# A change to a kernel

A Trainium2 kernel in raw Bass. Each change is traced through the code before it is run; then its result is given, and at the end why.

## The inputs

From the reference program:

~~~python
D_MODEL = 2048
BATCH = 1
SEQ = 256
DEPTH = 1
N_DIFF_HEADS = 8
DIFF_QK_DIM = 64
DIFF_V_DIM = 2 * DIFF_QK_DIM
N_DSA_HEADS = 8
DSA_HEAD_DIM = 128
N_IDX_HEADS = 16
IDX_DIM = 64
INDEX_TOPK = 256
D_FF = ((8 * D_MODEL // 3 + 255) // 256) * 256
ROPE_THETA = 500000.0
ROPE_FRACTION = 4
Q_BLOCK = 128
ADA_CHUNKS = 6
RMS_EPS = 1e-6
DIFF_Q = N_DIFF_HEADS * 2 * DIFF_QK_DIM
DIFF_K = N_DIFF_HEADS * 2 * DIFF_QK_DIM
DIFF_V = N_DIFF_HEADS * DIFF_V_DIM
DSA_Q = N_DSA_HEADS * DSA_HEAD_DIM
DSA_K = DSA_HEAD_DIM
DSA_V = DSA_HEAD_DIM
IDX_Q = N_IDX_HEADS * IDX_DIM
IDX_K = IDX_DIM
IDX_W = N_IDX_HEADS
PROJ_SIZES = (DIFF_Q, DIFF_K, DIFF_V, DSA_Q, DSA_K, DSA_V, IDX_Q, IDX_K, IDX_W)
PROJ_TOTAL = sum(PROJ_SIZES)
MIX_WIDTH = DIFF_V + N_DSA_HEADS * DSA_HEAD_DIM
GRID_W = 64
N_META = 16
EPS = 1e-6
NEG_INF = -1e30
NA_HEADS = 8
NA_HEAD_DIM = 128
NA_WIN_ROWS = 8
NA_WIN_COLS = 16
NA_COL_BLOCK = 16
NA_KEY_COLS = NA_COL_BLOCK + NA_WIN_COLS
MLA_HEADS = 8
MLA_Q_RANK = 512
def setup_inputs(seed=0):
    out = dict(first_inputs(seed))
    for name, value in second_inputs(seed + 1).items():
        if name != "x":
            out[name + "_2"] = value
    return out
def setup_inputs(seed=0):
    import zlib
    import numpy as np
    out = dict(_drawn_inputs(seed))
    spreads = {}
    factors = {'g_ffn_post': 3.429,
     'lambda_q1': 8.0,
     'na_q_g_2': 3.783,
     'na_k_g_2': 3.006,
     'na_meta_bias_2': 11.905,
     'mla_cq_g_2': 4.405,
     'mla_q_g_2': 4.319,
     'mla_k_g_2': 4.763,
     'conv_b_2': 30.433,
     'na_rpb_2': 5.655,
     'na_out_g_2': 2.758,
     'mla_out_g_2': 2.79,
     'ffn_norm_g_2': 4.083}
    for name, (base, spread) in spreads.items():
        noise = np.random.default_rng([zlib.crc32(name.encode()), seed]).standard_normal(out[name].shape)
        drawn = base * np.exp(spread * noise) if base else spread * noise
        out[name] = __import__('jax').numpy.asarray(drawn.astype(out[name].dtype))
    for name, factor in factors.items():
        out[name] = (out[name] * factor).astype(out[name].dtype)
    return out
~~~

## The kernel

This version passes the check below. Parts that the changes do not touch are left out, as marked.

~~~python
import math
from collections import deque
from contextlib import ExitStack
import numpy as np
import concourse.bass as bass
from concourse import mybir
P = 128
F32 = mybir.dt.float32
F32R = mybir.dt.float32r
I32 = mybir.dt.int32
ALU = mybir.AluOpType
ACT = mybir.ActivationFunctionType
# ... lines 13 to 15 left out
KD = D // P
FF = 5632
NM = 16
L = T + NM
# ... lines 20 to 26 left out
CHUNK_W = 512
# ... lines 28 to 59 left out
CON2, NCON2 = {}, 0
for _n, _w in [("rot_mla", P), ("dup_pe", P), ("dup_pe_rot", P), ("sel", 15), ("sel2", 15), ("pe8", 8),
               ("cols", 64), ("cos", L), ("sin", L)]:
    CON2[_n] = NCON2
    NCON2 += _w
def rotation(pairs):
    r = np.zeros((P, P), np.float32)
    for lo, hi in pairs:
        r[lo, hi] = -1.0
        r[hi, lo] = 1.0
    return r
def shape_constants():
    ident = np.eye(P, dtype=np.float32)
# ... lines 73 to 81 left out
    con0 = np.concatenate([ident, np.ones((P, P), np.float32), f64, f128], axis=1)
# ... lines 83 to 93 left out
    sel = np.zeros((2, P, 15), np.float32)
    sel[0, :, 7] = sel[1, :64, 7] = sel[1, 64:, 8] = 1.0
    pe8 = np.zeros((P, 8), np.float32)
    pe8[64:] = 1.0
# ... lines 98 to 104 left out
    con2 = np.concatenate([rm.T, dpe.T, (rm @ dpe).T, *sel, pe8, cols,
                           np.cos(ang).astype(np.float32), np.sin(ang).astype(np.float32)], axis=1)
    return [np.ascontiguousarray(a, dtype=np.float32) for a in (con0, con1, con2)]
# ... lines 108 to 112 left out
class Queues:
    ENGINES = ("sync", "scalar", "vector", "tensor", "gpsimd")
    def __init__(self, nc, ctx):
        self.nc, self.ctx = nc, ctx
        self.items = {e: [] for e in self.ENGINES}
        self.sems, self.count, self.owner = {}, {}, {}
        self.clock, self.ends, self.loads = dict.fromkeys(self.ENGINES, 0.0), {}, deque()
    def put(self, engine, fn, after, sig, by, price=0.3):
        after = [t for t in after if t is not None]
        if sig is not None:
# ... lines 123 to 129 left out
        if engine == "sync":
            self.loads.append((after, price, sig))
        elif fn:
# ... lines 133 to 135 left out
            if sig is not None:
                self.ends[sig].append((self.count[sig], start + price + (2.0 if by > 1 else SEMAPHORE[engine])))
        self.items[engine].append((fn, after, sig, by))
        return (sig, self.count[sig]) if sig is not None else None
    def end(self, token):
        sig, v = token
        while sig not in self.ends or not self.ends[sig] or self.ends[sig][-1][0] < v:
# ... lines 143 to 150 left out
            if s is not None:
                n = self.ends[s][-1][0] if self.ends[s] else 0
                self.ends[s].append((n + 16, self.clock["sync"] + 2.0))
        return self.known(token)
    def known(self, token):
        sig, v = token
# ... lines 157 to 159 left out
        lo, hi = 0, len(ends) - 1
        while lo < hi:
            mid = (lo + hi) // 2
            if ends[mid][0] < v:
                lo = mid + 1
            else:
                hi = mid
        return ends[lo][1]
    def pe(self, fn, after=(), sig=None, price=0.1):
        return self.put("tensor", fn, after, sig, 1, price)
    def act(self, fn, after=(), sig=None, price=0.3):
        return self.put("scalar", fn, after, sig, 1, price)
    def dve(self, fn, after=(), sig=None, price=0.3):
        return self.put("vector", fn, after, sig, 1, price)
    def pool(self, fn, after=(), sig=None):
        return self.put("gpsimd", fn, after, sig, 1)
    def dma(self, out, src, after=(), sig=None):
        return self.put("sync", lambda e: e.dma_start(out, src), after, sig, 16, 128 * 4 * width(out) / 3.6e5)
    def emit(self):
        with self.nc.Block() as block:
            for name in self.ENGINES:
                place = {"sync": block.sync, "scalar": block.scalar, "vector": block.vector,
                         "tensor": block.tensor, "gpsimd": block.gpsimd}[name]
                def body(engine, name=name):
                    seen = {}
                    for fn, after, sig, by in self.items[name]:
# ... lines 186 to 189 left out
                        if fn is None:
                            continue
                        ins = fn(engine)
                        if sig is not None:
                            ins.then_inc(self.sems[sig], by)
                place(body)
class Group:
    def __init__(self, w, kts, cols, tiles, moving, n, evac, before=None, native=(), moving32=None, later=None, gap=GAP, rows=CHUNK_K):
        self.w, self.kts, self.cols, self.tiles = w, kts, cols, tiles
        self.moving, self.n, self.evac, self.before = moving, n, evac, before
        self.native, self.moving32, self.later, self.gap, self.rows = native, moving32, later, gap, rows
# ... lines 201 to 205 left out
def build(nc, io, out_dram):
    with ExitStack() as ctx:
        q = Queues(nc, ctx)
        pe, act, dve, pool, dma = q.pe, q.act, q.dve, q.pool, q.dma
        BASE, BYTES = 16512, 212800
# ... lines 211 to 214 left out
            def new(self, name, shape, dt=F32):
                t = nc.alloc_sbuf_tensor_at(name, shape, dt, offset=self.off)
                self.off += size(shape)
                assert self.off <= BASE + BYTES, (name, self.off - BASE - BYTES)
                return t
        def alias(name, off, shape, dt=F32):
            return nc.alloc_sbuf_tensor_at(name, shape, dt, offset=off)
        R = Region(BASE)
        X = R.new("X", [P, KD, NQ2])
        AH = R.new("AH", [P, KD, L], F32R)
        MIX = alias("MIX", R.off, [P, KD, L])
        AL = R.new("AL", [P, KD, L], F32R)
        raw_off = R.off
        R.off += SLOTS * CHUNK_B
        con0 = R.new("con0", [P, 258])
        vec = R.new("vec", [P, NVEC])
        mod = R.new("mod", [P, 96])
        fold = R.new("fold", [P, 96])
        csil = R.new("csil", [P, 16])
        small = R.new("small", [P, 208])
        MB = R.new("MB", [P, 8, NM])
        rsA = R.new("rsA", [P, L])
        rsB = R.new("rsB", [P, L])
        con2 = alias("con2", R.off, [P, NCON2])
        RCK = alias("RCK", R.off + size([P, NCON2]), [P, L])
        rb = Region(R.off + size([P, NCON2]) + 4 * L)
        KPE2 = rb.new("KPE2", [P, L])
        QM, QRM = [rb.new(n, [P, 64]) for n in ("QM", "QRM")]
        PM, PMN = rb.new("PM", [P, 3, 8]), rb.new("PMN", [P, 4])
        MBR = rb.new("MBR", [P, 2, NM])
        assert rb.off - R.off <= 4 * NCON1 + 16 * T
        con1 = R.new("con1", [P, NCON1])
        rope1 = R.new("rope1", [P, 4, T])
        acc_off = R.off
        acc = [R.new(f"acc{i}", [P, 2, CHUNK_W]) for i in range(2)]
        rb = Region(acc_off)
        BIAS = [rb.new(f"BIAS{i}", [P, 2, L]) for i in range(3)]
# ... lines 252 to 257 stand in the diff
        slot_off = [raw_off + s * CHUNK_B for s in range(SLOTS)] + [BASE + BYTES - CHUNK_B * (s + 1) for s in range(2)] + [sqr_off]
        raw, whi, wlo = [], [], []
        def slot_at(off):
            for parts, name, dt in ((raw, "raw", F32), (whi, "whi", F32R), (wlo, "wlo", F32R)):
                parts.append(alias(f"{name}{len(parts)}", off, [P, CHUNK_K, CHUNK_W], dt))
            return len(raw) - 1
        for o in slot_off:
            slot_at(o)
        def part(parts, slot, k, w):
            return parts[slot][:, :, :].rearrange("p k n -> p (k n)")[:, 0:k * w].rearrange("p (k n) -> p k n", n=w)
        side_off = R.off
        R.off += SIDE
        p_off = R.off
        ident = con0[:, 0:P]
        ones = con0[:, P:2 * P]
        ps = [ctx.enter_context(nc.psum_tensor(f"ps{b}", [P, 512], F32)) for b in range(8)]
        free = [[] for _ in range(8)]
# ... lines 275 to 280 left out
        def c2(name, w=P):
            return con2[:, CON2[name]:CON2[name] + w]
        def cost(o, factor=1.0, fixed=0.07):
            return fixed + width(o) / 960 * factor
        def mul(o, a, b, after=(), sig="dve_seq"):
            return dve(lambda e: e.tensor_tensor(o, a, b, ALU.mult), after, sig, cost(o))
        def add(o, a, b, after=(), sig="dve_seq"):
            return dve(lambda e: e.tensor_tensor(o, a, b, ALU.add), after, sig, cost(o))
        def sub(o, a, b, after=(), sig="dve_seq"):
            return dve(lambda e: e.tensor_tensor(o, a, b, ALU.subtract), after, sig, cost(o))
        def vcopy(o, a, after=(), sig="dve_seq"):
            return dve(lambda e: e.tensor_copy(o, a), after, sig, cost(o))
        def zero(o, after=(), sig="dve_seq"):
            return dve(lambda e: e.memset(o, 0.0), after, sig, cost(o))
        def ts(o, a, s1, op0, s2=None, op1=None, after=(), sig="dve_seq"):
            if s2 is None:
                return dve(lambda e: e.tensor_scalar(o, a, s1, None, op0), after, sig, cost(o, 0.5))
            return dve(lambda e: e.tensor_scalar(o, a, s1, s2, op0, op1), after, sig, cost(o, 0.5))
        def stt(o, a, s, op0, b, op1, after=(), sig="dve_seq"):
            return dve(lambda e: e.scalar_tensor_tensor(out=o, in0=a, scalar=s, in1=b, op0=op0, op1=op1), after, sig,
                       cost(o, 1.0, 0.13))
        def add_max(o, a, b, mx, after=(), sig="dve_seq"):
            return dve(lambda e: e.tensor_tensor_reduce(out=o, in0=a, in1=b, scale=1.0, scalar=TAKEN, op0=ALU.add,
                                                        op1=ALU.max, accum_out=mx), after, sig, cost(o))
        def recip(o, a, after=(), sig="dve_seq"):
            return dve(lambda e: e.reciprocal(o, a), after, sig, cost(o))
        def acopy(o, a, after=(), sig="act_seq", scale=1.0):
            return act(lambda e: e.activation(o, a, ACT.Copy, scale=scale), after, sig, cost(o, 0.83))
        table = [None]
        def afn(o, a, f, after=(), sig="act_seq", **kw):
            load = 0.0
            if f in TABLES and TABLES[f] != table[0]:
                table[0], load = TABLES[f], 1.28
            return act(lambda e: e.activation(o, a, f, **kw), after, sig, cost(o, 0.83, 0.1) + load)
        def mm(o, l, r, start=True, stop=True, after=(), sig=None, shared=False):
            return pe(lambda e: e.matmul(o, l, r, start=start, stop=stop, skip_group_check=shared), after, sig,
                      max(width(o) / 2400 + 0.0025 if l.dtype == F32R else width(o) / 600, 0.1))
        def tr(o, a, k=P, after=(), sig=None):
            return pe(lambda e: e.transpose(o, a, con0[0:k, 0:k]), after, sig, 0.107)
        bias_dram = nc.dram_tensor("na_bias", (8, 2, P, T), F32, kind="Internal").ap()
# ... lines 321 to 331 left out
        def open_slots(slots, new):
            last = [c for c in plan if c["kind"] == "mm"][-1]
            for slot in new:
                slots.append(slot)
                user[slot], taken[slot] = last["release"], at["slot"]
        def place(c, release):
            c["slot"], c["free"] = take(ring, release)
            c["release"] = release
            if c["kind"] == "mm" and not c["native"]:
                c["hi"], c["hi_free"] = take(hi_ring, release)
            c["at"] = len(plan)
            plan.append(c)
        def feed_dma(c):
            if c["kind"] == "ada":
                for r in range(c["k"]):
                    c["land"] = dma(ada_part(c)[:, r, :, :], c["src"][:, r, :, :], [c["free"]], f"land{c['slot']}")
                return
            for src, o, w, k in c["src"]:
                c["land"] = dma(part(raw, c["slot"], k, c["width"])[:, :, o:o + w], src, [c["free"]], f"land{c['slot']}")
        def feed_conv(c):
            if c["kind"] == "ada":
                adas.append(c)
# ... lines 354 to 358 left out
            r, h = part(raw, c["slot"], k, w), part(whi, c["hi"], k, w)
            t = acopy(h, r, [c["land"], c["hi_free"]], "w_hi")
            los.append((c, part(wlo, c["slot"], k, w), r, h, t))
# ... lines 362 to 364 left out
        def feed_los(n=None):
            while los and (n is None or los[0][0]["at"] <= n + AHEAD or ripe(when("vector", los[0][-1], backlog=IDLE))):
                convert_lo()
        def convert_lo():
            c, lo, r, h, t = los.popleft()
            c["ready"] = sub(lo, r, h.bitcast(F32), [t], "w_lo")
        def feed_dmas(end):
            while at["dma"] < min(len(plan), end):
                feed_dma(plan[at["dma"]])
                at["dma"] += 1
        def feed(n):
            feed_los(n)
            feed_dmas(n + len(raw))
            while at["conv"] < len(plan) and at["conv"] <= n + 2 * AHEAD:
# ... lines 379 to 382 left out
        def plan_mm(group, i):
            kts = group.kts[i * group.rows:(i + 1) * group.rows]
            k = len(kts)
            at["mm"] += 1
            src, o = [], 0
            for lo, hi in group.cols:
                src.append((group.w[:, kts[0]:kts[0] + k, lo:hi], o, hi - lo, k))
                o += hi - lo
            place({"kind": "mm", "group": group, "native": i in group.native, "kts": kts, "k": k, "src": src, "width": o, "first": i == 0,
                   "last": (i + 1) * group.rows >= len(group.kts)}, ("mm_chunk", at["mm"]))
        def chunks_of(group):
            return (len(group.kts) + group.rows - 1) // group.rows
# ... lines 395 to 402 left out
        def plan_ada(t, n, far, k):
            at["ada"] += 1
            rows = CHUNK_W // (n * P)
            src = w_ada.rearrange("p k (s c) -> p k s c", c=far * P)[:, k:k + rows, t // far:t // far + 2, t % far * P:(t % far + n) * P]
            place({"kind": "ada", "t": t, "n": n, "far": far, "k0": k, "k": rows, "src": src}, ("ada_chunk", at["ada"]))
        def ada_part(c):
            return raw[c["slot"]][:, :, :].rearrange("p k n -> p (k n)").rearrange("p (k i n) -> p k i n", i=2, n=c["n"] * P)
        tok = {}
# ... lines 411 to 413 left out
        step = {"now": 0, "last": -9, "units": 0, "quarter": 0}
# ... lines 415 to 417 left out
        def when(engine, *toks, banks=(), backlog=BACKLOG):
            return engine, [t for t in toks if t], banks, backlog
        def ripe(cond):
# ... lines 421 to 425 left out
            at_ = now[0]
            if engine != "tensor":
                if q.clock[engine] > at_ + backlog:
                    return False
                at_ = max(at_, q.clock[engine])
            return all(q.end(t) <= at_ + SLACK for t in toks + [t for b in banks for t in free[b] if t])
        lane_cond = [None] * 4
        def spawn(gen, lane=None):
            if lane is None:
                lane = turn[0] % 2
                turn[0] += 1
            lanes[lane].append(gen(lane))
        def lane_step(ln, force=False):
            if not lanes[ln] or not (force or ripe(lane_cond[ln])):
                return False
            try:
                r = next(lanes[ln][0])
                lane_cond[ln] = None if r == "wait" else r
                return r != "wait"
# ... lines 445 to 448 left out
        def unit(keys, gen):
            waiting.append((keys, gen))
        def pipe_step(gap, force=False):
# ... lines 452 to 461 left out
            if waiting and ahead >= 2 and step["now"] - step["last"] >= gap and all(k in tok for k in waiting[0][0]):
                u = {"gen": waiting.popleft()[1](step["units"]), "steps": 1}
                step["units"] += 1
                step["last"] = step["now"]
                moved = True
                u["cond"] = next(u["gen"], "end")
                if u["cond"] != "end":
                    active.append(u)
# ... lines 470 to 477 left out
        def drain():
            while any(lanes) or waiting or active:
                assert pump(), "side tasks wait for one another"
        def need(*keys):
            while any(k not in tok for k in keys):
                yield "wait"
        def wait_for(*keys):
            while any(k not in tok for k in keys):
                assert pump(), keys
        def take_m(*toks):
            yield when("tensor", *toks)
            while True:
# ... lines 490 to 494 left out
                yield "wait"
        def pipe_banks():
            m_banks[:] = [M_BANK]
            while any(m_busy[b] for b in (S_BANK, T_BANK, O_BANK)):
# ... lines 499 to 503 left out
        def side(quarter, gap):
# ... lines 505 to 507 left out
            while adas and (len(adas) > ADA_LIMIT or ripe(when("vector", adas[0]["land"]))):
# ... lines 509 to 512 left out
        def run_mm(c):
# ... lines 514 to 524 left out
            for j, (kk, i) in enumerate(order):
# ... lines 526 to 530 left out
                last = c["last"] and kk == c["k"] - 1
# ... lines 532 to 651 left out
        def rsqrt_steps(dst, total, n, bufs, after, sig="rstd", addend=None, m=None, read=None):
            v, r, t = bufs
            if addend is None:
                tv = ts(v, total, 1.0 / n, ALU.mult, EPS, ALU.add, after, "rs_v")
            else:
                tv = stt(v, total, 1.0 / n, ALU.mult, addend, ALU.add, after, "rs_v")
            if m is not None:
                give_m(m, tv)
            if read:
                read(tv)
            tl = afn(r, v, ACT.Ln, [tv])
            te = afn(r, r, ACT.Exp, [tl], "rs_e", scale=-0.5)
            yield when("vector", te)
            a = mul(t, r, r, [te])
            b = stt(t, t, -0.5, ALU.mult, v, ALU.mult, [a])
            return stt(dst, t, 1.5, ALU.add, r, ALU.mult, [b], sig)
        def t3(w):
            return [tmp[:, j, 0:w] for j in range(3)]
        def sum_squares(src_of, ready_of, count, width, step, dst, n, key, also=()):
            def gen(lane):
                while evac_due[O_BANK]:
                    yield "wait"
# ... lines 674 to 691 left out
                def read(tv):
# ... lines 693 to 696 left out
        def add_squares(src_of, ready_of, count, width, dst, n, key, also=(), direct=0, backlog=BACKLOG):
            def gen(lane):
# ... lines 699 to 710 left out
                while evac_due[O_BANK]:
                    yield "wait"
# ... lines 713 to 724 left out
                def read(tv):
# ... lines 726 to 733 left out
        t_con0 = dma(con0[:, :], io["con0"], [], "ld_con0")
# ... lines 735 to 917 left out
        def index_scores(lane):
            yield from need("iw", "ikz", *[("iq", j) for j in range(8)])
            relu = [we, ws]
            for qt in range(2):
# ... lines 922 to 924 left out
                made, read = {}, {}
# ... lines 926 to 947 left out
                for r in range(8):
                    src, dst = (cur, other) if r % 2 == 0 else (other, cur)
# ... lines 950 to 1036 left out
        def dsa_unit(h, qt):
            def gen(u):
# ... lines 1039 to 1061 left out
                hi, lo = B2H[:, h, qt * P:(qt + 1) * P], B2L[:, h, qt * P:(qt + 1) * P]
# ... lines 1063 to 1081 left out
        def first_group(cols, tiles, evac, native=range(8)):
# ... lines 1083 to 1119 left out
        for t, n, chunks in ((0, 4, ()), (4, 4, (0, 1)), (8, 4, (2, 3)), (12, 2, (4,)), (14, 2, (5, 6))):
            due, count = [(g, i) for i in chunks for g in first], KD * n // 4
            for a in range(count):
                plan_ada(t, n, 16, a * 4 // n)
                while due and len(due) * max(count - LAG, 1) > (count - 1 - a) * len(chunks) * len(first):
# ... lines 1125 to 1133 left out
        def ada_among(n, group):
            chunks, done = chunks_of(group), [0, 0]
            def between():
                done[0] += 1
                while done[1] < n * done[0] // chunks:
# ... lines 1139 to 1144 left out
        for h0 in (0, 4):
# ... lines 1146 to 1148 left out
            for h in range(h0, h0 + 4):
                for qt in range(2):
                    unit([("sq", h), "sk", "sv", ("selb", 1)], dsa_unit(h, qt))
# ... lines 1152 to 1154 left out
        written = [[("dk", 0)], [], [("dv", 0), ("dv", 1)], [("sq", 0)], [("dq", 1)], [("dk", 1)], [], [("sq", 1)]]
# ... lines 1156 to 1168 left out
        def evac_o1(c):
            def evac(i, acc_, done):
                tok["mix1", 4 * c + i] = acopy(MIX[:, 4 * c + i, 0:T], acc_[:, 0:T], [done], "mix1")
# ... lines 1172 to 1190 left out
        while rest_ada:
# ... lines 1192 to 1211 left out
        def residual_tiles(Y, width, rs, ga, gs, name, key, after):
            t, t2 = {}, {}
            for k in range(KD + 2):
# ... lines 1215 to 1217 left out
                if 0 < k <= KD:
                    j = k - 1
                    tok[name, j] = stt(X[:, j, 0:T], Y[:, j, 0:width], ga[:, j:j + 1], ALU.mult, X[:, j, 0:T], ALU.add, [t[j]], name)
                    t2[j] = acopy(AH[:, j, 0:T], X[:, j, 0:T], [tok[name, j]], "m_hi", scale=gs[:, j:j + 1])
# ... lines 1222 to 1227 left out
        def x1_columns():
            tok["ga"] = mul(ga, mod[:, 32:48], vn("g_attn_post", 0, 16), [tok[m] for m in mods(32, 80)])
            tok["gsf"] = stt(gsf, mod[:, 64:80], 1.0, ALU.add, vn("g_ffn_pre", 0, 16), ALU.mult)
            for j in (T, T + 1):
                t = acopy(AH[:, :, j], mod[:, 48:64], [tok["mod", 63]], "m_hi")
                sub(AL[:, :, j], mod[:, 48:64], AH[:, :, j].bitcast(F32), [t], "m_lo")
        def x1_tiles(lane):
# ... lines 1235 to 1238 left out
            tok["con2"] = dma(con2[:, :], io["con2"], [tok["x1", KD - 1]], "ld_con2")
# ... lines 1240 to 1245 left out
        def gate_unit1(i, acc_, done, bank):
# ... lines 1247 to 1250 left out
            tok["sg", i] = afn(SG[:, i, :], G[:, i, 0:T], ACT.Silu, [t, u, tok.get(("sgf", i))], "gate_s", bias=sc(i))
# ... lines 1252 to 1261 left out
        def hidden_parts(part, w, n, a, t):
            yield
            t = acopy(CH[:, n, :], a, [t, down_end[part]], "act_hi")
            yield
            tok["act", w, n] = tok["fa", n % 2] = sub(CL[:, n, :], a, CH[:, n, :].bitcast(F32), [t], "act_lo")
# ... lines 1267 to 1291 left out
        def evac_down1(part, c):
            def evac(i, acc_, done):
                n = 4 * c + i
                if part == 0:
                    tok["ff1", n] = acopy(FFB[:, n, :], acc_[:, 0:T], [done], "ff1")
# ... lines 1297 to 1302 left out
        def meta_tokens(lane):
            mg = tmp[:, 0, 0:T].rearrange("p (k t) -> p k t", k=KD)
            sq = tmp[:, 1, 0:T].rearrange("p (k t) -> p k t", k=KD)
            t = mul(mg, MT[:, :, :], gm.unsqueeze(2).to_broadcast([P, KD, NM]), [tok["ld_meta"], t_vec])
            u = acopy(AH[:, :, T:L], mg, [t, ffn1_gu_end], "m_hi")
            t = afn(sq, MT[:, :, :], ACT.Square, [tok["ld_meta"]], "sq")
            yield when("vector", u, t)
            tok["m2_meta"] = sub(AL[:, :, T:L], mg, AH[:, :, T:L].bitcast(F32), [u], "m_lo")
            t = dve(lambda e: e.reduce_sum(small[:, 184:200], sq.rearrange("p k t -> p t k"), AX_X), [t], "meta_sum")
            tok["meta"] = vcopy(X[:, :, T:NQ2], MT[:, :, 0:2], [tok["ld_meta"]], "meta")
            mb = yield from take_m(t)
            t = mm(ps[mb][:, 0:NM], ones, small[:, 184:200], after=[t] + free[mb], sig="sq_sum")
            yield when("vector", t)
            tok["rs2m"] = yield from rsqrt_steps(rsB[:, T:L], ps[mb][:, 0:NM], D, [tmp[:, j, T:L] for j in range(3)], [t], m=mb)
# ... lines 1317 to 1332 left out
        R3 = Region(p_off)
        QN = R3.new("QN", [P, 8, NQ2])
        QA = alias("QA", p_off, [P, 8, NQ2])
        qr_off = R3.off
        QR = R3.new("QR", [P, 4, NQ2])
        BNH = alias("BNH", R3.off, [P, 8, NQ2], F32R)
        kn_off = R3.off
        KN = R3.new("KN", [P, 8, L])
        BNL = alias("BNL", R3.off, [P, 8, NQ2], F32R)
        VB = R3.new("VB", [P, 3, 8, P])
        rc_ = Region(R3.off)
        BMH = R3.new("BMH", [P, 8, NQ2], F32R)
        BML = R3.new("BML", [P, 8, NQ2], F32R)
# ... lines 1346 to 1349 left out
        assert rc_.off <= R3.off
        KA = R3.new("KA", [P, 8, L])
        VA = R3.new("VA", [P, 3, 8, P])
        rc_ = Region(kn_off)
        CQ = rc_.new("CQ", [P, 4, NQ2])
        CK = rc_.new("CK", [P, 2, L])
        assert rc_.off <= kn_off + size([P, 8, L])
        KRP = [R3.new(f"KRP{i}", [P, L]) for i in range(2)]
        KR = R3.new("KR", [P, L])
        r = Region(side_off)
        E2 = r.new("E2", [P, L])
        S2 = [r.new(f"S2{i}", [P, L]) for i in range(2)]
        A2 = [r.new(f"A2{i}", [P, L]) for i in range(2)]
# ... lines 1363 to 1369 stand in the diff
            m_banks[:] = [M_BANK]
            for h in range(8):
                for qt in range(2):
                    unit([("qr", h // 2), "rq", ("kn", h), ("vb", 7)], mla_unit(h, qt))
            for h in range(8):
                for qt in range(2):
                    unit([("qa", h), ("ka", h), ("va", h), "bm_meta"], na_unit(h, qt))
            spawn(pad("bm", BMH, BML), 3)
            spawn(pad("bn", BNH, BNL), 3)
            spawn(x2_tiles, 0)
            spawn(sum_squares(lambda k: X[:, k, 0:T], lambda k: [("x2", k)], KD, T, 1, rsB[:, 0:T], D, "rs2"), 1)
        def x2_tiles(lane):
# ... lines 1382 to 1384 left out
            last = [tok["x2", KD - 1]]
            for o in [pT2[0][:, :, :], pT2[1][:, :, :], QM[:, :], QRM[:, :], PM[:, :, :], PMN[:, :], SSA[:, :], SSB[:, :], VB[:, 2, :, :], VA[:, 2, :, :]]:
                tok["zeros"] = pool(lambda e, o=o: e.memset(o, 0.0), last, "zeros")
# ... lines 1388 to 1394 left out
        def evac_ckv(i, acc_, done):
# ... lines 1396 to 1403 left out
            t = acopy(CKH[:, i, :], CK[:, i, :], [tok["ck32", i]], "ck_hi", scale=g)
            if i == 1:
                spawn(sum_squares(lambda k: CK[:, k, :], lambda k: [("ck32", k)], 2, L, 2, RCK[:, :], 256, "rck", ["con2"]), 0)
            def low():
                tok["ck", i] = stt(CKL[:, i, :], CK[:, i, :], g, ALU.mult, CKH[:, i, :].bitcast(F32), ALU.subtract, [t], "ck_lo")
            rest.append(low)
            return [tok["ck32", i]]
        def evac_cq(i, acc_, done):
            g = v1("mla_cq_g", i)
            tok["cq32", i] = mul(CQ[:, i, :], acc_[:, 0:NQ2], rsB[:, 0:NQ2], [done], "cq32")
            t = acopy(CQH[:, i, :], CQ[:, i, :], [tok["cq32", i]], "cq_hi", scale=g)
            def low():
                tok["cq", i] = stt(CQL[:, i, :], CQ[:, i, :], g, ALU.mult, CQH[:, i, :].bitcast(F32), ALU.subtract, [t], "cq_lo")
            rest.append(low)
            if i == 3:
                spawn(sum_squares(lambda k: CQ[:, k, :], lambda k: [("cq32", k)], 4, NQ2, 2, rsA[:, 0:NQ2], 512, "rcq"), 0)
            return [tok["cq32", i]]
# ... lines 1421 to 1426 stand in the diff
            m = ps[mb][:, 0:L]
            t = mm(m, c2("dup_pe"), y, after=[u, tok["con2"]] + free[mb], sig="pe_dup")
            yield when("vector", t)
            a = mul(z, m, c2("cos", L), [t])
            give_m(mb, a)
            mb = yield from take_m()
            m = ps[mb][:, 0:L]
            t = mm(m, c2("dup_pe_rot"), y, after=free[mb], sig="pe_dup")
            yield when("vector", t)
            b = mul(s, m, c2("sin", L), [t])
            give_m(mb, b)
# ... lines 1438 to 1463 stand in the diff
            mb = yield from take_m(t)
            for i in range(2):
                t = tr(ps[mb][:, rows * i:rows * i + rows], w[0:rows, i * P:(i + 1) * P], k=rows, after=[t] + free[mb], sig="transposed")
            tok["w", lane] = t
            yield when("scalar", t)
            tok[key] = acopy(dst, ps[mb][:, 0:2 * rows].rearrange("p (i h) -> p i h", i=2), [t, u], "rq", scale=scale)
            give_m(mb, tok[key])
        RQ = small[:, 96:112].rearrange("p (i h) -> p i h", i=2)
# ... lines 1472 to 1504 left out
        def tokens2(src, dst, h, key, t_raw, slot):
            def gen(lane):
# ... lines 1507 to 1509 left out
                for k in range(2):
                    t = tr(b[:, k * P:(k + 1) * P], src[:, k * P:(k + 1) * P], after=[t_raw] + free[mb], sig="transposed")
                t = tr(b[0:NM, 2 * P:3 * P], src[:, T:L], sig="transposed")
# ... lines 1513 to 1516 left out
                acopy(dst[:, 0:2, h, :], b[:, 0:2 * P].rearrange("p (k d) -> p k d", k=2), [t], None)
                tok[key] = acopy(dst[0:NM, 2, h, :], b[0:NM, 2 * P:3 * P], [tok["zeros"]], "v_tok")
# ... lines 1519 to 1521 left out
        def mla_roots(lane):
            items = [(QN[:, h, :], sel("sel", h, 8), [tok["qn32", h]], False) for h in range(8)]
            items += [(QR[:, j, :], sel("sel2", 2 * j, 8), [tok["qr32", j]], False) for j in range(4)]
            t = yield from head_roots(lane, items, 8, NQ2, 192)
            tok["qr_sq"] = t
            yield from root_columns(lane, t, 8, RQ, RQM, MLA_SCALE, "rq")
        def mla_rope(j):
            def gen(lane):
                yield from need("qr_sq")
                y, v = QR[:, j, :], W[lane][0][:, 0:NQ2]
                t = ts(y, y, v1("mla_q_rope_g"), ALU.mult, after=[tok["qr_sq"]], sig="qr_g")
                mb = yield from take_m(t)
                m = ps[mb][:, 0:NQ2]
                u = mm(m, c2("rot_mla"), y, after=[t] + free[mb], sig="qr_rot")
                yield when("vector", u)
                a = mul(v, m, c2("sin", NQ2), [u, tok["w", lane]])
                give_m(mb, a)
                b = mul(y, y, c2("cos", NQ2), [u])
                tok["w", lane] = tok["qr", j] = add(y, y, v, [a, b], "qr")
            return gen
# ... lines 1542 to 1553 stand in the diff
                mul(KRP[h // 2][rows, :], KR[rows, :], m[rows, :], [u, tok["kr"]])
                tok["kn", h] = stt(KN[:, h, :], KN[:, h, :], fold[:, 93:94], ALU.mult, m, ALU.mult, [u, tok["g_mla"]], "kn")
                give_m(mb, tok["kn", h])
        def softmax_e(u, rows, s, bias, rq, t, free_bias=None):
            n = s.shape[-1]
            mx, nm, sm = [st(u, i)[0:rows] for i in range(3)]
            src = S2[u % 2][0:rows, 0:n]
            if bias is None:
                t1 = dve(lambda e: e.tensor_tensor_reduce(out=src, in0=s, in1=ones[0:rows, 0:1].to_broadcast([rows, n]), scale=1.0,
# ... lines 1563 to 1566 left out
            else:
                t1 = acopy(src, s, [t, tok.get(("s2", u % 2)), tok["rqn"]], "scaled", scale=rq)
                free[S_BANK] = [t1]
                yield
                t1 = add_max(src, src, bias[0], mx, [t1] + bias[1])
# ... lines 1572 to 1575 left out
            t2 = tok["s2", u % 2] = afn(E2[0:rows, 0:n], src, ACT.Exp, [t1, tok.get("e2")], "exps", bias=nm,
                                 scale=rq if bias is None else 1.0, accum_out=sm)
            yield
            rc = st(u, 3)[0:rows]
            t = recip(rc, sm, [t2])
            tok["e2"] = ts(A2[u % 2][0:rows, 0:n], E2[0:rows, 0:n], rc, ALU.mult, after=[t, tok.get(("a2", u % 2))], sig="probs")
# ... lines 1582 to 1584 left out
        def softmax_t(u, qt, t):
# ... lines 1586 to 1592 left out
            acopy(pT2[qt][:, 0:2, :], ps[T_BANK][:, 0:2 * P].rearrange("p (k q) -> p k q", k=2),
                  [t1, tok.get(("pT2", qt)), tok["zeros"]], None)
            t1 = acopy(pT2[qt][0:NM, 2, :], ps[T_BANK][0:NM, 2 * P:3 * P], [], "pT_copy")
# ... lines 1596 to 1598 left out
        def weigh(h, qt, V, tv, BHI, BLO, SS, g, name, t, also):
# ... lines 1600 to 1604 left out
            hi, lo = BHI[:, h, cols], BLO[:, h, cols]
            t1 = acopy(hi, o, [t1] + also, "mix_hi", scale=g)
            t2 = afn(SQS[:, :], o, ACT.Square, [tok.get("sqs")], "sq")
            yield
            t1 = stt(lo, o, g, ALU.mult, hi.bitcast(F32), ALU.subtract, [t2], "mix_lo")
# ... lines 1610 to 1612 left out
        def meta_query(lane, hs, scores, n, softmax, V, tv, p_at, BHI, BLO, SS, g, key, also):
            r = len(hs)
            src, e = [W[lane][i][0:r, 0:n] for i in range(2)]
# ... lines 1616 to 1622 left out
            t, scale = softmax(src, o, mx, nm, [t, tok.get(("w", lane))])
            give_m(mb, t)
            yield when("scalar", t)
            t = afn(e, src, ACT.Exp, [t], "exps", bias=nm, scale=scale, accum_out=sm)
# ... lines 1627 to 1635 left out
            for j, (k, w) in enumerate(blocks):
                t = acopy(p_at(j)[0:w, :], ps[mb][0:w, j * r:(j + 1) * r], [t1, tok["zeros"], tok.get("p_meta")], "pT_copy")
# ... lines 1638 to 1648 left out
            m, q2 = W[lane][2][:, 0:r], W[lane][2][:, 16:16 + r]
            t1 = mul(m, o, g, [t1, tok["w", lane]])
            t2 = afn(q2, o, ACT.Square, [t1], "sq")
            give_m(mb, t1, t2)
            hi, lo = BHI[:, hs[0]:hs[0] + r, T], BLO[:, hs[0]:hs[0] + r, T]
            t1 = acopy(hi, m, [t1] + also, "mix_hi")
# ... lines 1655 to 1658 left out
            tok["w", lane] = tok[key] = sub(lo, m, hi.bitcast(F32), [t1], "mix_lo")
# ... lines 1660 to 1674 left out
        def mla_meta(lane):
# ... lines 1676 to 1682 left out
            def softmax(src, o, mx, nm, after):
                t = dve(lambda e: e.tensor_tensor_reduce(out=src, in0=o, in1=ones[0:8, 0:1].to_broadcast([8, L]), scale=1.0,
# ... lines 1685 to 1688 left out
        def out_norm(dst, key, heads, SS):
            def gen(lane):
                yield from need(*heads)
                mb = yield from take_m(tok["sqs"])
                m = ps[mb][:, 0:NQ2]
                t = mm(m, ones, SS[:, 0:NQ2], True, True, [tok["sqs"]] + free[mb], "sq_sum")
                yield when("vector", t)
                tok[key] = yield from rsqrt_steps(dst, m, 1024, t3(NQ2), [t], m=mb)
            return gen
        def na_keys(c):
# ... lines 1699 to 1708 stand in the diff
                    give_m(mb, tok["ka", h])
            return gen
        def na_roots(c):
            def gen(lane):
                hs = range(4 * c, 4 * c + 4)
                t = yield from head_roots(lane, [(QA[:, h, :], sel("sel", h % 4, 4), [tok["qa32", h]], False) for h in hs], 4, NQ2, P)
                yield from root_columns(lane, t, 4, RQN[:, :, 4 * c:4 * c + 4], rqn_meta(c), float(P) ** -0.5, "rqn")
                for h in hs:
# ... lines 1717 to 1747 left out
        def expand_bias():
            for qt in range(2):
                for r in range(2):
                    src = bass.AP(rpb.tensor, (7 - (2 * qt + r)) * 64 + 15, [[960, 8], [-1, 64], [1, T]])
                    dst = bias_dram[:, qt, 64 * r:64 * r + 64, :]
                    tok["bias_dram"] = q.put("gpsimd", lambda e, dst=dst, src=src: e.dma_start(dst, src),
                                             [tok["x1", KD - 1]], "st_bias", 16)
        def na_bias(h):
            i = h % 3
            b = BIAS[i]
            src = bias_dram[h].rearrange("t p k -> p t k")
            t = q.put("gpsimd", lambda e: e.dma_start(b[:, :, 0:T], src),
                      [tok.get(("bias_free", i)), tok["zeros"], tok["bias_dram"]], f"ld_bias{i}", 16)
            for qt in range(2):
                v = b[:, qt, 0:T].rearrange("p (r c) -> p r c", r=4)
                pool(lambda e, v=v: e.tensor_tensor(v, v, c2("cols", 64).unsqueeze(1).to_broadcast([P, 4, 64]), ALU.add),
                     [t, tok["con2"]], "na_bias")
# ... lines 1765 to 1779 left out
        def na_meta(c):
            def gen(lane):
# ... lines 1782 to 1787 left out
                def softmax(src, o, mx, nm, after):
                    t1 = acopy(src, o, after, "scaled", scale=rqn_meta(c))
                    t1 = add_max(src, src, MBR[0:4, c, :], mx, [t1, tok["ld_mb"]])
# ... lines 1791 to 1816 left out
        def from_mix(k):
            hi, lo, name, h = (BNH, BNL, "bn", k) if k < 8 else (BMH, BML, "bm", k - 8)
            wait_for((name, h, 0), (name, h, 1), meta := "bm_meta" if k >= 8 else ("bn_meta", h // 4), ("pad", name))
            return hi[:, h, :], lo[:, h, :], [tok[name, h, 0], tok[name, h, 1], tok[meta], tok["pad", name]]
        def pad(name, hi, lo):
            def gen(lane):
                yield from need((name, 0, 0))
                zero(hi[:, :, T + 1:NQ2].bitcast(F32), [tok[name, 0, 0]], "cleared")
                tok["pad", name] = zero(lo[:, :, T + 1:NQ2].bitcast(F32), [], "cleared")
# ... lines 1826 to 1829 left out
        def evac_out(half, c):
            def evac(i, acc_, done):
# ... lines 1832 to 1837 left out
                def residual():
                    u = tok["x_out", n] = add(X[:, n, :], X[:, n, :], o, [t], "x3")
                    if half:
                        tok["x3", n] = u
                        m[0] = acopy(AH[:, n, 0:NQ2], X[:, n, :], [u], "m_hi", scale=g2[:, n:n + 1])
                        rest.append(low)
                def low():
                    tok["m3", n] = stt(AL[:, n, 0:NQ2], X[:, n, :], g2[:, n:n + 1], ALU.mult, AH[:, n, 0:NQ2].bitcast(F32),
                                       ALU.subtract, [m[0]], "m_lo")
                rest.append(residual)
                return [t]
            return evac
        FO = alias("FO", qr_off, [P, 4, NQ2])
# ... lines 1851 to 1864 left out
        def gate_unit2(c):
            def evac(i, acc_, done, bank):
# ... lines 1867 to 1872 left out
                t = afn(a, g[:, 1:T + 1], ACT.Identity, [u, tok.get(("cv", i % 2))], "conv", scale=conv_w(1, n), bias=v1("conv_b", n))
# ... lines 1874 to 1877 left out
                tok["sg", i] = tok["cv", i % 2] = afn(SG[:, i, :], a, ACT.Silu, [t, tok.get(("sgf", i))], "gate_s")
# ... lines 1879 to 1889 left out
        def evac_down2(part, c):
            def evac(i, acc_, done):
# ... lines 1892 to 1896 left out
                if c < 3 and i == 3:
                    stores.append(dma(out_t[:, 4 * c:4 * c + 4, :], FFB[:, 4 * c:4 * c + 4, :], [t], f"out{c}"))
                elif c == 3:
                    stores.append(dma(out_t[:, n, :], FFB[:, n, :], [t], f"out{n}"))
# ... lines 1901 to 1913 left out
        while ("rope", 0) not in tok:
# ... lines 1915 to 1927 left out
def tiles(a):
    return np.ascontiguousarray(a.reshape(-1, P, a.shape[-1]).transpose(1, 0, 2))
def kernel(**inputs):
    import concourse.bacc as bacc
    from concourse.bass_utils import run_bass_kernel_spmd
    a = {k: np.asarray(v) for k, v in inputs.items()}
# ... lines 1934 to 1952 left out
    con0, con1, con2 = shape_constants()
# ... lines 1954 to 1974 left out
    for name, v in host.items():
        v = np.ascontiguousarray(v)
        arrays[f"in_{name}_dram"] = v
        io[name] = nc.dram_tensor(f"in_{name}_dram", v.shape, mybir.dt.from_np(v.dtype), kind="ExternalInput").ap()
# ... lines 1979 to 1982 left out
~~~

## The check

Each version is built for the chip and then run in the instruction-level simulator with its race detector on. The run must end, and the outputs must be finite and agree with the reference within bounds. A version can fail by a data race, a semaphore race, a deadlock, NaN or inf, wrong values, a read of memory that it has not written, or a refusal by the build. The simulator fills memory that was never written with NaN and refuses most reads of bytes that still belong to an earlier tile.

## Change 1, to the kernel above

~~~diff
--- before.py
+++ after.py
@@ -252,6 +252,7 @@
         SSA = rb.new("SSA", [P, L])
         SQS = rb.new("SQS", [P, P])
         assert rb.off <= R.off
+        tmp_off = R.off
         tmp = R.new("tmp", [P, 3, L])
         sqr_off = R.off
         SQR = R.new("SQR", [P, 4, L])
@@ -1363,7 +1364,11 @@
         pT2 = [r.new(f"pT2{i}", [P, 3, P]) for i in range(2)]
         SSB = r.new("SSB", [P, L])
         KRP += [r.new(f"KRP{i}", [P, L]) for i in range(2, 4)]
+        w_off = [r.off, r.off + 3 * 4 * L, tmp_off]
         W = [[r.new(f"W{i}{j}", [P, L]) for j in range(3)] for i in range(2)] + [t3(L)]
+        WR = [[alias(f"WR{i}{j}", w_off[i] + 4 * L * j, [P, L], F32R) for j in range(3)] for i in range(3)]
+        WH = r.new("WH", [P, L], F32R)
+        SELR = R3.new("SELR", [P, 46], F32R)
         assert r.off <= side_off + SIDE, r.off - side_off
         def start_b2():
             wait_for("r_ff", *mods(80, 96))
@@ -1421,6 +1426,8 @@
         def pe_keys(lane):
             s, y, z = W[lane][0][:, :], W[lane][1][:, :], W[lane][2][:, :]
             yield from need("zeros")
+            acopy(SELR[:, 0:38], con2[:, CON2["sel"]:CON2["sel"] + 38], [tok["con2"]], None)
+            tok["selr"] = acopy(SELR[0:8, 38:46], ident[0:8, 0:8], [t_con0], "selr")
             tok["kpe2"] = afn(KPE2[:, :], KR[:, :], ACT.Square, [tok["kpe"]], "sq")
             u = ts(y, KR[:, :], v1("mla_k_rope_g"), ALU.mult, after=[tok["kpe"], tok.get(("w", lane))], sig="pe_g")
             mb = yield from take_m(u, tok["con2"])
@@ -1438,26 +1445,42 @@
             tok["w", lane] = tok["kr"] = add(KR[:, :], z, s, [a, b, tok["kpe2"]], "kr")
         def head_roots(lane, items, rows, n, dim):
             b = [x[:, 0:n] for x in W[lane]]
+            low, high = WR[lane][0:2], [WR[lane][2], WH]
             mb = yield from take_m()
             o = ps[mb][0:rows, 0:n]
-            tiles, read = {}, {}
-            for i in range(0, len(items) + 2, 2):
-                for k in range(max(i - 2, 0), min(i, len(items))):
-                    tile, t = tiles[k]
-                    read[k] = mm(o, items[k][1], tile, k == 0, k == len(items) - 1, t + (free[mb] if k == 0 else []), "sq_sum")
-                for k in range(i, min(i + 2, len(items))):
+            u, last = {}, len(items) - 1
+            for k in range(len(items) + 1):
+                if k <= last:
                     src, _, after, squared = items[k]
-                    if squared:
-                        tiles[k] = (src, after)
-                    else:
-                        r = b[k % len(b)]
-                        tiles[k] = (r, [afn(r, src, ACT.Square, after + [tok.get(("w", lane)), read.get(k - len(b))], "sq")])
-                if i < len(items):
-                    yield when("tensor", *[u for k in range(i, min(i + 2, len(items))) for u in tiles[k][1]])
-            yield when("vector", read[len(items) - 1])
-            return (yield from rsqrt_steps(b[2][0:rows], o, dim, [x[0:rows] for x in b[0:3]], [read[len(items) - 1]], m=mb))
+                    hi = high[k % 2][:, 0:n]
+                    t = after if squared else [afn(b[k % 2], src, ACT.Square, after + [tok.get(("w", lane)), u.get((k - 2, 1))], "sq")]
+                    th = acopy(hi, src if squared else b[k % 2],
+                               t + [tok.get(("w", lane)), u.get((k - 2, 1)), tok.get("wh") if k % 2 else None], "sq_hi")
+                    u[k, 2] = sub(low[k % 2][:, 0:n], src if squared else b[k % 2], hi.bitcast(F32), t + [th, u.get((k - 2, 1))], "sq_lo")
+                    u[k, 0] = th
+                if k:
+                    j = k - 1
+                    mm(o, items[j][1], high[j % 2][:, 0:n], j == 0, False, [u[j, 0]] + (free[mb] + [tok["selr"]] if j == 0 else []))
+                    u[j, 1] = mm(o, items[j][1], low[j % 2][:, 0:n], False, j == last, [u[j, 2]], "sq_sum")
+                    if j % 2:
+                        tok["wh"] = u[j, 1]
+                if k <= last:
+                    yield when("tensor", u[k, 2])
+            yield when("vector", u[last, 1])
+            return (yield from rsqrt_steps(b[2][0:rows], o, dim, [x[0:rows] for x in b[0:3]], [u[last, 1]], m=mb))
+        def root_parts(lane, rows, t):
+            w = W[lane][2][0:rows, :]
+            hi, lo = [x[0:rows, :] for x in WR[lane][0:2]]
+            th = acopy(hi, w, [t], "root_hi")
+            yield when("vector", th)
+            return hi, lo, sub(lo, w, hi.bitcast(F32), [th], "root_lo")
+        def root_row(o, i, rows, hi, lo, after):
+            one = SELR[0:rows, 38 + i:39 + i].to_broadcast([rows, P])
+            mm(o, one, hi, True, False, after)
+            return mm(o, one, lo, False, True, [], "root_rows")
         def sel(name, i, rows):
-            return con2[:, CON2[name] + 7 - i:CON2[name] + 7 - i + rows]
+            at_ = CON2[name] - CON2["sel"] + 7 - i
+            return SELR[:, at_:at_ + rows]
         def root_columns(lane, t, rows, dst, last, scale, key):
             w = W[lane][2]
             u = acopy(last, w[0:rows, T:T + 1], [t], "rq", scale=scale)
@@ -1542,12 +1565,13 @@
         def mla_keys(lane):
             yield from need("kr")
             items = [(KN[:, h, :], sel("sel", h, 8), [tok["kn32", h]], False) for h in range(8)]
-            items.append((KPE2[:, :], c2("pe8", 8), [tok["kpe2"]], True))
+            items.append((KPE2[:, :], SELR[:, 30:38], [tok["kpe2"]], True))
             t = yield from head_roots(lane, items, 8, L, 192)
+            hi, lo, t = yield from root_parts(lane, 8, t)
             for h in range(8):
                 mb = yield from take_m(t)
                 m = ps[mb][:, 0:L]
-                u = mm(m, ident[0:8, h:h + 1].to_broadcast([8, P]), W[lane][2][0:8, :], after=[t] + free[mb], sig="root_rows")
+                u = root_row(m, h, 8, hi, lo, [t] + free[mb])
                 tok["w", lane] = u
                 yield when("vector", u)
                 rows = slice(64 * (h % 2), 64 * (h % 2) + 64)
@@ -1699,10 +1723,11 @@
             def gen(lane):
                 hs = range(4 * c, 4 * c + 4)
                 t = yield from head_roots(lane, [(KA[:, h, :], sel("sel", h % 4, 4), [tok["ka32", h]], False) for h in hs], 4, L, P)
+                hi, lo, t = yield from root_parts(lane, 4, t)
                 for h in hs:
                     mb = yield from take_m(t)
                     m = ps[mb][:, 0:L]
-                    u = mm(m, ident[0:4, h % 4:h % 4 + 1].to_broadcast([4, P]), W[lane][2][0:4, :], after=[t] + free[mb], sig="root_rows")
+                    u = root_row(m, h % 4, 4, hi, lo, [t] + free[mb])
                     tok["w", lane] = u
                     yield when("vector", u)
                     tok["ka", h] = stt(KA[:, h, :], KA[:, h, :], fold[:, 94:95], ALU.mult, m, ALU.mult, [u, tok["g_na"]], "na_n")
~~~

### Trace

1. Hunks in order.
   - `tmp_off = R.off` records the offset just before `tmp`.
   - `w_off`, `WR` (nine F32R aliases over the three lanes' `W` tiles), `WH` (new, 1,088 bytes, side region) and `SELR` (new, 184 bytes, R3).
   - `pe_keys`: two ACT copies fill `SELR`, signal `selr`.
   - `head_roots`: single F32 matmul per item becomes a high and a low F32R matmul, with `sq_hi`, `sq_lo` and `tok["wh"]`.
   - `root_parts` (signals `root_hi`, `root_lo`), `root_row` (`root_rows`), and `sel` now slicing `SELR`.
   - `mla_keys` and `na_keys` call these.

2. Aliases. `size([P, L])` is 272 × 4 = 1,088 bytes, a multiple of 32. `w_off[0] = r.off` is taken before the six `W` tiles, lane 1 starts 3 × 1,088 later, and lane 2 is `tmp_off`, where `t3(L)` slices `tmp[:, j, 0:L]` at stride 1,088. So `WR[i][j]` covers exactly the bytes of `W[i][j]`. The aliases' offsets agree, provided `size` adds no padding; `con2`/`RCK` with `4 * L` rest on the same figure.

3. Space. Side bytes: E2 1,088, S2 and A2 4,352, pT2 2 × 1,536 = 3,072, SSB 1,088, two KRP 2,176, W 6,528: 18,304. With `WH`: 19,392. `SIDE` stands in left-out lines, so the assert cannot be decided; nor can the end of R3, since the `SLOTS` and `CHUNK_K` values are hidden. These remain as an open risk of a refused build.

4. `SELR` contents. `con2` order is sel 15, sel2 15, pe8 8, giving 38 columns; the identity takes 38 to 45. `sel("sel", 0, 8)` yields columns 7:15, whose first column is the ones column; `sel("sel", 7, 8)` yields 0:8, one in the last. `sel("sel2", 6, 8)` yields 15 + 1 = 16:24, with column 22 (local 6) and 23 (local 7) set for the two halves. pe8 is `30:38`. Row reads use `38 + i` for i up to 7, on partitions 0:8 or 0:4, which the second copy wrote. All values are 0 or 1, exact in F32R.

5. Is the first `SELR` copy, with signal None, covered by `selr`? The second copy follows it on ACT. The Trainium skill gives ScalarE's queue as strict FIFO; whether completion of the second implies the first is the form already used by `tokens2` (first copy None, `v_tok` on the second). Every reader's first matmul carries `[tok["selr"]]`. Could `tok["selr"]` be absent? `mla_keys` needs `kr`, set at the end of `pe_keys`. `mla_roots`, `na_keys` and `na_roots` have no such `need`; their spawn lines are left out, but `pe_keys` belongs to the earlier ckv group, so `selr` is likely set first. Earlier holders of the `SELR` bytes: ACT has by then run queue entries such as `ck_hi`, waiting on `ck32`, which lies behind x2 and thus the previous layer's readers.

6. `head_roots`, nine items (mla_keys).
   - k=0: `afn` writes W0; `th` copies to high[0] = W2; `sub` writes WR0 over W0, same address per element. Each waits on its predecessor, and the first on `tok["w", lane]`.
   - k=1: W1, WH, WR1; then j=0 matmuls: high waits `u[0, 0]`, bank free and selr; low waits `u[0, 2]`, signals `sq_sum` into `u[0, 1]`.
   - k=2: `afn` overwrites W0 after `u[0, 1]`. That token is on the low matmul; the skill states that MATMULs complete in program order, so the high read of W2 is done as well, and the low matmul's wait on `sq_lo` means the `sub` read of W2 is past.
   - k=8: squared, src KPE2; hi goes to W2 after `u[6, 1]`, low to WR0. j=8 has stop true. k=9: j=8 only.
   The accumulation starts at j=0 and stops at j=last, all into one bank.

7. Suspicion: `WH` is one buffer for three lanes. `tok["wh"]` is set only when the odd matmul is put, one trip after the copy, with a yield between. If lane 0 yields after k=1 and lane 1 then runs its own k=1, lane 1's copy would wait only for the older token and overwrite lane 0's data. Can two lanes be in the loop together? Each first does `mb = yield from take_m()` and gives the bank back only inside `rsqrt_steps` at `give_m(m, tv)`, after every matmul is put. `start_b2` sets `m_banks[:] = [M_BANK]`, a single bank, before any of these generators' work. So loops are exclusive, and when the next lane starts, `tok["wh"]` names the last odd matmul. Closed by `m_banks[:] = [M_BANK]`, barring a hidden line that widens the list during the phase.

8. After the loop. `rsqrt_steps` takes v=W0, r=W1, t=dst=W2 and waits `u[last, 1]`, behind which all high and low reads are complete. The old code's waits on `read[...]` map to the `u[k-2, 1]` tokens; none is lost.

9. `root_parts`. `t` is the last `stt`, which read r=W1 and wrote W2; v=W0 was read one step earlier with a wait. `acopy` to WR0 waits t; `sub` to WR1 waits `root_hi`. For rows 8 or 4 and n = L, every column read was written. `root_row`: high with start and `after` (root_lo, so root_hi too), low with stop on the same bank. `tok["w", lane] = u` names the low matmul, so the next task in the lane cannot overwrite WR0 or WR1 early. `root_columns` still reads W2.

10. Lane 2 lies in `tmp`, which `t3` also serves. `rsqrt_steps` with `t3` writes all three thirds, and the old root rows already read the third one after giving the bank back, so any overlapping t3 user would have hit W2 as well. Left-out lines might use only `tmp` 0 and 1; they cannot be judged.

11. Operand legality. Both matmul operands are F32R and produced by F32R-typed writes. N is 258 or 272, fitting the 2 KiB bank. M is 8 or 4; the skill mentions float32r matmuls with M below 128 without trouble. The stationary broadcast has step 0, as the earlier `ident` broadcast did in F32; the skill does not say more for F32R. hi plus lo keeps the accuracy near fp32.

12. Weighing: no certain fault is found. Riskiest new access is the shared `WH`, closed by the single M bank. What remains is hidden room in `SIDE` and R3 and the F32R broadcast. The forecast is that the version will pass.

Verdict before the run: it passes the check (chance of passing: 75 in 100).

### Result

The version failed with a data race.

~~~text
RaceCondition: Single-core race (core 0)
WRITE(WH_238) without proper synchronization with prior op READ(WH_238) which is PE instruction #9758, but this WRITE is only synchronized with PE instructions through #9744.
Prior Instruction I-23141 :  PE Matmult wait:S[sq_hi]>=17 out=[dt.float32@ps7_set:[[512, 8], [1, 272]]] in=[dt.float32r@WH_238_set:[[272, 128], [1, 272]], dt.float32r@SELR_239_set+6:[[46, 128], [1, 8]]] start_tensor_calc=False stop_tensor_calc=False tile_size=(128, 32) tile_position=(0, 0) 
Current Instruction I-4507 : ACT Activation wait:S[sq]>=106 out=[dt.float32r@WH_238_set:[[272, 128], [1, 258]]] in=[dt.float32@W01_224_set:[[272, 128], [1, 258]], 0, 1, 0] func=ActivationFunctionType.Copy  update:S[sq_hi]++1
~~~

## Trying a fix

Step 7 raised this hazard on `WH` and closed it wrongly with `m_banks[:] = [M_BANK]`. The read is item 1 of `mla_keys`: 8 rows, 272 columns, `SELR` offset 6, `sq_hi` 17. The write is a 258-column lane 0 copy from `W01`. PE coverage stops at #9744, before #9758, so loops overlap. A repair must reserve `WH` across the yields.

~~~diff
--- before.py
+++ after.py
@@ -1447,4 +1447,7 @@
             b = [x[:, 0:n] for x in W[lane]]
             low, high = WR[lane][0:2], [WR[lane][2], WH]
+            while tok.get("wh_held"):
+                yield "wait"
+            tok["wh_held"] = True
             mb = yield from take_m()
             o = ps[mb][0:rows, 0:n]
@@ -1467,4 +1470,5 @@
                 if k <= last:
                     yield when("tensor", u[k, 2])
+            tok["wh_held"] = False
             yield when("vector", u[last, 1])
             return (yield from rsqrt_steps(b[2][0:rows], o, dim, [x[0:rows] for x in b[0:3]], [u[last, 1]], m=mb))
~~~

Only one `head_roots` loop at a time can now put copies into `WH`. The flag drops after the last matmul is put, so the next loop's first odd copy waits on a current `tok["wh"]`, whose low matmul follows the high read. No bytes are added. The flag is taken before the bank, and no bank holder waits for it, so a deadlock is unlikely. A second fault behind the first, likely in lane 2's `tmp` or in accuracy, remains the main risk. Chance of passing: 80 in 100.

The patched version passed the check.

The run confirms that reserving `WH` removes the reported race and that no other fault shows in the check; the patched version was not run on a chip. The flag cures the fault but adds more order than needed: it spans even items and the wait for a bank, so `head_roots` loops no longer overlap. "A repair must reserve `WH` across the yields" is too strong: one `WH` per lane would also do, space permitting. That "no bank holder waits for it" rests in part on left-out lines; the run shows only that no deadlock arose.

## Why change 1 failed

A copy into `WH` can wait only for a token that exists when the copy is queued. `tok["wh"]` is set one trip after the odd copy, behind a yield, so another lane's copy queued in between waits for an older matmul and not for the pending read; this follows from the code and the message. Before the change, the squares lay in the lane's own `W` tiles, guarded by `tok["w", lane]` and the local `read` tokens.

On a chip (not run) the engines are independent processors tied by semaphores, so the copy can overwrite `WH` before the matmul streams it, giving wrong sums.

The trace in hindsight. Step 7 went wrong. It asked the right question, but closed it with "So loops are exclusive", resting on `m_banks[:] = [M_BANK]` in `start_b2`. That assumed the list stays at one bank for the whole phase. The printed `pipe_banks` writes that same list and then tests `m_busy[b] for b in (S_BANK, T_BANK, O_BANK)`, which hints that a task may take other banks as well. The step's own hedge, "barring a hidden line that widens the list", conceded that the closing line did not close it. The message refutes exclusivity: had the loops been exclusive, `tok["wh"]` would have named a low matmul later than the reader. A token published a yield after the write, on a buffer without a lane index, was visible in the diff. The patched version makes the loops exclusive by a flag of their own, and passes.

Step 12 repeated the error with "closed by the single M bank", and the forecast rested on it. Step 11's "M is 8 or 4" holds for `head_roots` only, since the stationary operand in `root_row` is `[rows, P]` and M there is 128, which has no part in this failure. Step 6 holds within one lane only. The space that step 3 left open is settled: the version built.

To carry over. When a change adds one scratch tile used by several interleaved generators, and nothing else is known to keep them apart, check that its release token is published, or the tile marked as held until it is, before the first yield after the write, or give each generator that can overlap another a tile of its own; do not rely on a bank pool to keep the generators apart unless every line that resizes the pool is known.
